# A change to a kernel

A Trainium2 kernel in raw Bass. Each change is traced through the code before it is run; then its result is given, and at the end why.

## The inputs

From the reference program:

~~~python
D_MODEL = 1024
BATCH = 1
SEQ = 1024
DEPTH = 1
DEC_BATCH = 8
DEC_SEQ = 1
PAST_LEN = 2048
PAGE_SIZE = 128
HEAD_DIM = 64
ROT_DIM = HEAD_DIM // 4
ROPE_THETA = 500000.0
A_HEADS = 8
A_KV_HEADS = 2
A_GROUP = A_HEADS // A_KV_HEADS
IDX_HEADS = 8
IDX_DIM = 32
IDX_ROT_DIM = IDX_DIM // 4
TOPK_MAX = 256
B_WINDOWS = (128, 512, 2048)
B_DILATIONS = (1, 4, 16)
B_GROUPS = 3
B_HPG = 4
B_HEADS = B_GROUPS * B_HPG
QBLK = 128
MOE_GROUPS = 4
EXPERTS_PER_GROUP = 4
N_EXPERTS = MOE_GROUPS * EXPERTS_PER_GROUP
TOP_IN_GROUP = 2
D_EXPERT = 256
ALPHA = (2.0 * DEPTH) ** 0.25
BETA = (8.0 * DEPTH) ** -0.25
LN_EPS = 1e-5
A_WIDTH = A_HEADS * HEAD_DIM
B_OUT_WIDTH = B_HPG * HEAD_DIM
IN_SIZES = (A_HEADS * HEAD_DIM, A_KV_HEADS * HEAD_DIM, A_KV_HEADS * HEAD_DIM,
            IDX_HEADS * IDX_DIM, IDX_DIM, IDX_HEADS,
            B_HEADS * HEAD_DIM, B_HEADS * HEAD_DIM, B_HEADS * HEAD_DIM,
            D_MODEL, D_MODEL)
IN_WIDTH = sum(IN_SIZES)
~~~

The reference program's inputs, by name, type and shape:

~~~text
x_prompt: float32 [1, 1024, 1024]
x_sample: float32 [8, 1, 1024]
cache_k: float32 [1, 160, 128, 2, 64]
cache_v: float32 [1, 160, 128, 2, 64]
cache_idx_k: float32 [1, 160, 128, 32]
state_win1: float32 [1, 8, 128, 2, 4, 64]
state_win2: float32 [1, 8, 512, 2, 4, 64]
state_win3: float32 [1, 8, 2048, 2, 4, 64]
page_table: int32 [8, 16]
c_prompt: float32 [1, 1024]
c_sample: float32 [8, 1024]
w_ada: float32 [1, 1024, 6144]
b_ada: float32 [1, 6144]
w_in: float32 [1, 1024, 5416]
w_up_a: float32 [1, 512, 1024]
w_up_b: float32 [1, 256, 1024]
w_o: float32 [1, 1024, 1024]
ln1_g: float32 [1, 1024]
ln1_b: float32 [1, 1024]
ln2_g: float32 [1, 1024]
ln2_b: float32 [1, 1024]
w_rg: float32 [1, 1024, 4]
b_rg: float32 [1, 4]
w_re: float32 [1, 1024, 16]
b_re: float32 [1, 16]
w1: float32 [1, 16, 1024, 256]
w3: float32 [1, 16, 1024, 256]
w2: float32 [1, 16, 256, 1024]
~~~

## The kernel

This version passes the check below. Parts that the changes do not touch are left out, as marked.

~~~python
import numpy as np
import concourse.bass as bass
from concourse import mybir
F32 = mybir.dt.float32
F32R = mybir.dt.float32r
BF16 = mybir.dt.bfloat16
I32 = mybir.dt.int32
ACT = mybir.ActivationFunctionType
ALU = mybir.AluOpType
AX = mybir.AxisListType
P = 128
D = 1024
KD = D // P
T = 1024
NT = T // P
NS = 8
# ... lines 17 to 36 left out
CA = 2 * AW + 40
# ... lines 38 to 43 left out
class Chain:
# ... lines 45 to 57 left out
    def leave(self, turns):
        assert self.n - self.start == self.steps, (self.n - self.start, self.steps)
        self.at, self.n = 0, self.start + turns * self.steps
class Arena:
    def __init__(self, nc):
        self.offsets = {}
        self.nc, self.off, self.end = nc, (nc.sbuf_base + 63) // 64 * 64, nc.sbuf_usable_end
    def __call__(self, name, shape, dt=F32):
        size = {F32: 4, F32R: 4, I32: 4, BF16: 2}[dt] * int(np.prod(shape[1:]))
        h = self.nc.alloc_sbuf_tensor_at(name, shape, dt, offset=self.off)
        self.offsets[name] = self.off
        self.off = (self.off + size + 63) // 64 * 64
        assert self.off <= self.end, (name, self.off - self.end)
        return h
    def rest(self, name, shape):
        return self.nc.alloc_sbuf_tensor_at(name + "_rest", shape, F32R, offset=self.offsets[name])
# ... lines 74 to 84 left out
def split(chain, vec, x, high, rest):
    chain.link(vec.tensor_copy(high, x))
    return vec.tensor_tensor(rest, x, high.bitcast(F32), ALU.subtract)
# ... lines 88 to 91 left out
def declare(nc, ins, outs):
# ... lines 93 to 100 left out
    k.sb = Arena(nc)
    sb = k.sb
# ... lines 103 to 124 left out
    k.mod_f = sb("mod_f", [P, 2 * KD, NS + 1])
# ... lines 126 to 135 left out
def place_sparse(k):
    sb = k.sb
# ... lines 138 to 143 left out
    k.xt_a = [sb(f"xt{u}", [P, KD, P]) for u in range(2)]
    k.ht_a = [sb(f"ht{u}", [P, KD, P]) for u in range(2)]
    sb.off = loads
# ... lines 147 to 156 left out
    k.w_b_hi0 = k.nc.alloc_sbuf_tensor_at("w_b_high_first", [P, KD, CB], F32R, offset=sb.offsets["w_b1"])
    k.w_b_hi = k.nc.alloc_sbuf_tensor_at("w_b_high_next", [P, KD, CB], F32R, offset=sb.offsets["w_b0"])
    k.w_b_lo = [sb.rest(f"w_b{g}", [P, KD, CB]) for g in range(BG)]
    k.iq_t = sb("iq_t", [P, 2, T])
    k.ik_t = sb("ik_t", [P, T])
# ... lines 162 to 166 left out
    here, sb.off = sb.off, k.hs_at
    k.hs = sb("hs_t", [P, KD, NS])
    sb.off = here
# ... lines 170 to 180 left out
def stage_modulation(k):
    nc, sb, ins = k.nc, k.sb, k.ins
    sb.off = k.mark_w_b
# ... lines 184 to 190 left out
    assert sb.off <= k.mark_index
# ... lines 192 to 201 left out
    with nc.Block(no_gpsimd_drain=True) as block:
# ... lines 203 to 215 left out
        def _(act):
# ... lines 217 to 220 left out
            for c in range(NCH):
# ... lines 222 to 224 left out
                nc.scalar.copy(quarters[c % 2][:], bank(k, c % 2)).then_inc(quarters_taken, 1)
# ... lines 226 to 249 left out
        def _(dve):
# ... lines 251 to 254 left out
            for c in range(NCH):
                dve.wait_ge(sum_done, c + 1)
                out = bank(k, 2 + c % 2)
                for j in range(4):
                    f = 4 * c + j
                    ins_ = dve.tensor_scalar(k.mod_f[:, f, :], out[:, j * 9:j * 9 + 9], bias_f[:, f:f + 1],
                                             1.0 if f >= KD else 0.0, ALU.add, ALU.add)
                ins_.then_inc(evac_done, 1)
    sb.off = k.after_w_a
# ... lines 264 to 271 left out
def stage_project_sparse(k):
    nc, sb, ins, outs = k.nc, k.sb, k.ins, k.outs
    xt, ht, w_a = k.xt_a, k.ht_a, k.w_a
    here, sb.off = sb.off, sb.offsets["w_b1"]
    w_hi = sb("w_a_high", [P, KD, CA], F32R)
    ht_hi = [sb(f"ht_high{u}", [P, KD, P], F32R) for u in range(2)]
    assert sb.off <= k.mark_b
    sb.off = here
    w_lo, ht_lo = sb.rest("w_a", [P, KD, CA]), [sb.rest(f"ht{u}", [P, KD, P]) for u in range(2)]
# ... lines 281 to 285 left out
    assert sb.off <= k.pages_at
    k.pages = nc.alloc_sbuf_tensor_at("page_list", [1, NS * NPG], I32, offset=k.pages_at)
    here, sb.off = sb.off, sb.offsets["w_b0"]
    k.kt_early = [sb(f"keys_t{h}", [P, NS, 256]) for h in range(EARLY_HALVES)]
    assert sb.off <= sb.offsets["w_b1"]
    sb.off = here
    k.early_at = sb.off
    pieces = [nc.alloc_sbuf_tensor_at("index_keys_t0", [P, 4, 512], F32, offset=sb.offsets["s_a"]), sb("index_keys_t1", [P, 2, 512]),
              nc.alloc_sbuf_tensor_at("index_keys_t2", [P, 2, 512], F32, offset=k.spare_at)]
    k.ikt_first = pieces[0]
    k.ikt = {b: pieces[p][:, i, :] for b, (p, i) in {0: (0, 0), 4: (0, 1), 1: (0, 2), 2: (0, 3), 3: (1, 0), 5: (1, 1), 6: (2, 0), 7: (2, 1)}.items()}
    ik_rows = sb("index_key_rows", [P, NS, 4], I32)
    ik_page, ik_part = sb("index_key_page", [P, NS, 4], I32), sb("index_key_part", [P, 1], I32)
    assert sb.off <= k.pages_at, (sb.off, k.pages_at)
    S = k.semaphore
# ... lines 301 to 303 left out
    h_raw, h_high, h_ready = S("ha_raw"), S("ha_high"), S("ha_ready")
# ... lines 305 to 314 left out
    with nc.Block(no_gpsimd_drain=True) as block:
        @block.sync
        def _(sp):
# ... lines 318 to 323 left out
            for n in range(NT):
                u = n % 2
                if n + 2 < NT:
                    sp.wait_ge(h_raw, n + 1)
                    sp.dma_start(xt[u][:].rearrange("p k t -> p (k t)"), ins["x_tiles"][n + 2]).then_inc(x_loaded[u], 16)
# ... lines 329 to 343 left out
        def _(pe):
            def products(n):
# ... lines 346 to 349 left out
                for chunks in (((0, 512), (512, 512)), ((1024, 40),)):
                    if len(chunks) == 1 and n == SAMPLES_AFTER + 1:
                        pe.wait_ge(ps_taken, 1)
                    for kk in range(KD):
                        if n == 0:
                            pe.wait_ge(w_rest, kk + 1)
                        for c, w in chunks:
                            out = bank(k, 3 * u + c // 512)
                            last = matmul_split(nc, out[:, 0:w], ht_hi[u][:, kk, :], ht_lo[u][:, kk, :], w_hi[:, kk, c:c + w],
# ... lines 359 to 392 left out
        def _(act):
            def high_part(n):
                act.wait_ge(h_raw, n + 1)
                nc.scalar.copy(ht_hi[n % 2][:], ht[n % 2][:]).then_inc(h_high, 1)
            def take_queries(n):
                act.wait_ge(trans_done, n + 1)
                nc.scalar.copy(k.q_t[:, :, n * P:(n + 1) * P], bank(k, 6).rearrange("p (g c) -> p g c", g=4)).then_inc(q_taken, 1)
            for kk in range(KD):
# ... lines 401 to 403 left out
                nc.scalar.copy(w_hi[:, kk, :], w_a[:, kk, :]).then_inc(w_high, 1)
            high_part(1)
            for n in range(NT):
# ... lines 407 to 413 left out
                nc.scalar.copy(pa[u][:, 512:1024], bank(k, 3 * u + 1))
                nc.scalar.copy(pa[u][:, 1024:1056], bank(k, 3 * u + 2)[:, 0:32])
# ... lines 416 to 422 left out
        def _(dve):
            ch = Chain(dve, dve_chain)
            sh, sc = k.mod_f[:, 0:KD, NS:NS + 1], k.mod_f[:, KD:2 * KD, NS:NS + 1]
            def modulate(n):
# ... lines 427 to 430 left out
                for kk in range(KD):
                    last = dve.tensor_scalar(ht[u][:, kk, :], xt[u][:, kk, :], sc[:, kk, :], sh[:, kk, :], ALU.mult, ALU.add)
                last.then_inc(h_raw, 1)
            def take_keys(n):
# ... lines 435 to 438 left out
                ch.do(dve.tensor_copy(k.iq_t[:, :, cols], src[:, P:3 * P].rearrange("p (g c) -> p g c", g=2)))
                dve.tensor_copy(k.ik_t[:, cols], src[:, 3 * P:4 * P]).then_inc(k_taken, 1)
# ... lines 441 to 446 left out
            def take_samples():
# ... lines 448 to 458 left out
                dve.sem_inc(ps_taken, 1)
# ... lines 460 to 463 left out
            for kk in range(KD):
                dve.wait_ge(w_high, kk + 1)
                dve.tensor_tensor(w_lo[:, kk, :], w_a[:, kk, :], w_hi[:, kk, :].bitcast(F32), ALU.subtract).then_inc(w_rest, 1)
            modulate(1)
            dve.wait_ge(k.const_sem, 2 * 16)
            ch.link(dve.tensor_tensor(k.hs[:], k.xs_t[:], k.mod_f[:, KD:2 * KD, 0:NS], ALU.mult))
            dve.tensor_tensor(k.hs[:], k.hs[:], k.mod_f[:, 0:KD, 0:NS], ALU.add).then_inc(hs_ready, 1)
# ... lines 471 to 483 left out
        def _(pool):
            def rest_part(n):
                pool.wait_ge(h_high, n + 1)
                pool.tensor_tensor(ht_lo[n % 2][:], ht[n % 2][:], ht_hi[n % 2][:].bitcast(F32), ALU.subtract).then_inc(h_ready, 1)
# ... lines 488 to 504 left out
    sb.off = k.mark_index
def stage_index_scores(k):
    nc, sb, ins = k.nc, k.sb, k.ins
    retire(k)
    here, sb.off = sb.off, sb.offsets["w_b2"]
    kt = k.kt_early + [sb(f"keys_t{h}", [P, NS, 256]) for h in (3, 4, 5)]
    assert sb.off <= k.mark_b
    sb.off = here
    relu = [nc.alloc_sbuf_tensor_at("relu0", [P, 4, T], F32, offset=sb.offsets["w_b1"]), sb("relu1", [P, 4, T])]
    kt.append(nc.alloc_sbuf_tensor_at("keys_t6", [P, NS, 256], F32, offset=sb.offsets["w_b1"] + 16 * T))
    kt.append(sb("keys_t7", [P, NS, 256]))
    k.xb_at = (sb.off + 1023) // 1024 * 1024
    k.xb = [nc.alloc_sbuf_tensor_at(f"xb{u}", [P, KD, P], F32, offset=k.xb_at + 4 * D * u) for u in range(2)]
    iq_rep = nc.alloc_sbuf_tensor_at("iq_rep", [NS, IH, 4, ID], F32, offset=k.xb_at)
    sb.off = k.xb_at + 2 * 4 * D
    iq_d = sb("iq_diag", [P, NS, 4, IH])
    q_z = sb("q_placed", [P, NS, 32])
    own_kt = sb("own_kt", [P, NS])
    emask, wmask = sb("head_mask", [NS, 2, P]), sb("sum_mask", [P, 2, 32])
    spread = sb("weights_spread", [NS, 2, P])
    weight, wsum = sb("head_weight", [P, 2]), sb("sum_weights", [P, 2, 32])
    rows32 = sb("slot_scores", [32, 512])
    own = sb("own_dots", [NS, IH, ID])
    own_sum, own_score = sb("own_sum", [NS, IH]), sb("own_score", [NS, 1])
    kt_rows, kt_page, kt_part = sb("key_rows", [P, 32], I32), sb("key_page", [P, 32], I32), sb("key_part", [P, 1], I32)
    assert sb.off <= k.early_at, (sb.off, k.early_at)
    S = k.semaphore
    dots_done, relu_done, relu_used, added = S("dots_done"), S("relu_done"), S("relu_used"), S("score_added")
# ... lines 533 to 539 stand in the diff
    own_done, own_taken = S("own_scores_done"), S("own_scores_taken")
    keys_done, keys_taken = S("key_scores"), S("key_scores_taken")
    ikd_done, ikd_relu, sum_done, sum_taken = S("index_dots"), S("index_dots_relu"), S("index_sums"), S("index_sums_taken")
    own_score_ready, scores_stored = S("own_score_ready"), S("slot_scores_stored")
    w_high, w_rest_done = S("w_b0_high"), S("w_b0_rest")
    dve_chain = S("dve_chain_i")
    chunks = {t: [(c, min(512, P * (t + 1) - c)) for c in range(0, P * (t + 1), 512)] for t in range(2, NT)}
    items = [(t, g, i) for t in range(2, NT) for g in range(2) for i in range(len(chunks[t]))]
    heads = [(t, g, r) for t in range(2, NT) for g in range(2) for r in range(4)]
    proj = k.proj_s
    def items_of(t):
        return [x for x in items if x[0] == t]
# ... lines 552 to 560 left out
    with nc.Block(no_gpsimd_drain=True) as block:
        @block.sync
        def _(sp):
# ... lines 564 to 579 left out
            for u in range(2):
                sp.dma_start(k.xb[u][:].rearrange("p k t -> p (k t)"), ins["x_tiles"][u]).then_inc(xb_loaded, 16)
            sp.dma_start(k.score_d[:, 0:PAST].rearrange("b (j c) -> b j c", j=4), rows32[:]).then_inc(scores_stored, 16)
            sp.wait_ge(scores_stored, 32)
            sp.wait_ge(xb_loaded, 32)
# ... lines 585 to 597 left out
        def _(pe):
            def place_free(before):
# ... lines 600 to 609 left out
                else:
                    pe.wait_ge(relu_done, items.index(before) + 1)
            def dots(what):
                t, g, i = what
                c, w = chunks[t][i]
                for r in range(4):
                    quarter = slice(32 * r, 32 * r + 32)
                    last = nc.tensor.matmul(psum(what, r)[:, 0:w], k.iq_t[quarter, g, t * P:(t + 1) * P], k.ik_t[quarter, c:c + w],
                                            start=True, stop=True)
                last.then_inc(dots_done, 1)
# ... lines 620 to 641 left out
            def keys(which):
                pe.wait_ge(queries_ready, 1)
                for h in range(4 * which, 4 * which + 4):
                    if h >= EARLY_HALVES:
                        pe.wait_ge(kt_loaded[h], 16 * 16)
                    out = place_of(f"keys{which}")[:, (h % 4) * 256:(h % 4 + 1) * 256]
# ... lines 648 to 677 left out
                    index_keys()
                elif what == "sums":
                    index_sums()
                else:
                    dots(what)
        @block.scalar
        def _(act):
            def rectify(what):
                t, g, i = what
                c, w = chunks[t][i]
                act.wait_ge(dots_done, items.index(what) + 1)
                if i == 0 and t >= 3:
# ... lines 690 to 695 stand in the diff
                    nc.scalar.activation(k.ikt_first[:, 0:2, :], place_of(what)[:, 0:1024].rearrange("p (b c) -> p b c", b=2), ACT.Relu)\
# ... lines 697 to 702 stand in the diff
                elif what not in ("queries", "own", "sums"):
                    rectify(what)
            act.wait_ge(w_loaded, 16)
            act.wait_ge(relu_used, heads.index((NT - 1, 0, 3)) + 1)
            for kk in range(KD):
                nc.scalar.copy(k.w_b_hi0[:, kk, :], k.w_b[0][:, kk, :]).then_inc(w_high, 1)
        @block.vector
        def _(dve):
            ch = Chain(dve, dve_chain)
            part = k.page_part[:].broadcast_to([P, NS])
            dve.scalar_tensor_tensor(k.runs[:], k.page_rows[:], float(PARTS), part, ALU.mult, ALU.add).then_inc(runs_ready, 1)
            dve.wait_ge(rows_loaded, 16 * 2)
# ... lines 715 to 728 left out
            def place():
# ... lines 730 to 742 left out
                dve.sem_inc(queries_ready, 1)
            def weigh():
# ... lines 745 to 747 left out
                dve.sem_inc(own_taken, 1)
# ... lines 749 to 754 left out
            for x, (t, g, r) in enumerate(heads):
# ... lines 756 to 758 left out
                dve.wait_ge(relu_done, items.index((t, g, len(chunks[t]) - 1)) + 1)
# ... lines 760 to 762 left out
                else:
                    dve.wait_ge(relu_used, x)
                    dve.scalar_tensor_tensor(acc, relu[g][:, r, 0:width], w, acc, ALU.mult, ALU.add).then_inc(relu_used, 1)
                if h == IH - 1:
                    dve.wait_ge(relu_used, x + 1)
                    dve.tensor_tensor(acc[:, width - P:width], acc[:, width - P:width], k.causal[:], ALU.add)\
                        .then_inc(added, 1)
                if t == 2 and h == 0:
                    prepare()
                if t == 3 and h == 3:
                    place()
                if t == 4 and h == 3:
# ... lines 775 to 780 stand in the diff
                    .then_inc(w_rest_done, 1)
# ... lines 782 to 787 stand in the diff
    nc, sb, ins, outs = k.nc, k.sb, k.ins, k.outs
    prefix = k.thresholds[:, 0:NT - 2]
    xt = k.xb
    ht = [sb(f"hb{u}", [P, KD, P]) for u in range(2)]
    ht_lo = [sb.rest(f"hb{u}", [P, KD, P]) for u in range(2)]
    ht_hi = [sb(f"hb_high{u}", [P, KD, P], F32R) for u in range(2)]
    pb = [sb(f"pb{u}", [P, 512]) for u in range(2)]
    qk_t = [sb(f"qkb_t{r}", [P, 4, P]) for r in range(3)]
    vb = [sb(f"vb{r}", [P, BH, HD]) for r in range(3)]
    probs = [sb("probs_b0", [P, BH, 2 * P])]
    part = [sb(f"part{u}", [P, 264]) for u in range(2)]
    tmp1 = sb("tmpb1", [P, 8, ROT])
    tmp2 = sb("tmpb2", [P, 8, ROT])
    assert sb.off <= k.xb_at
    sb.off = k.xb_at + 2 * 4 * D
# ... lines 803 to 809 left out
    w_hi = {0: k.w_b_hi0, 2: k.w_b_hi, 1: k.w_b_hi}
    w_lo = k.w_b_lo
    S = k.semaphore
    x_loaded = [S("xb_loaded0"), S("xb_loaded1")]
    k_stored = [S("kb_stored0"), S("kb_stored1")]
    v_stored = [S(f"vb_stored{r}") for r in range(3)]
    flash_stored = [S("part_stored0"), S("part_stored1")]
    h_raw, h_high, h_ready = S("hb_raw"), S("hb_high_ready"), S("hb_ready")
    w_reloaded, w_high, w_rest = S("w_b1_reloaded"), S("w_b_high"), S("w_b_rest")
    qk_done, v_done, qk_taken, v_taken = S("qkb_product"), S("vb_product"), S("qkb_taken"), S("vb_taken")
    rotated, trans_done, trans_taken = S("qkb_rotated"), S("qkb_transposed"), S("qkb_t_taken")
    s_done, max_done, exp_done, pt_done = S("sb_done"), S("maxb_done"), S("expb_done"), S("ptb_done")
# ... lines 822 to 830 stand in the diff
    LANE = CB // 4
    VS = PV[:, 256:256 + LANE]
    widths = [P * (t + 1) for t in range(2, NT)]
    tiles = [(g, t) for g in (0, 2, 1) for t in range(NT)]
    N = len(tiles)
    def has_left(n):
        g, t = tiles[n]
        return (g == 0 and t > 0) or (g == 1 and t % 2 == 1)
    def row_of(n):
        return tiles[n][0] * NT + tiles[n][1]
    lefts = [sum(has_left(m) for m in range(n)) for n in range(N + 1)]
    with nc.Block(no_gpsimd_drain=True) as block:
        @block.sync
        def _(sp):
            def load(n):
                sp.dma_start(xt[n % 2][:].rearrange("p k t -> p (k t)"), ins["x_tiles"][row_of(n)]).then_inc(x_loaded[n % 2], 16)
# ... lines 847 to 874 left out
        def _(pe):
            def products(n, out, first, last_col, kk):
                g, u = tiles[n][0], n % 2
                return matmul_split(nc, out, ht_hi[u][:, kk, :], ht_lo[u][:, kk, :], w_hi[g][:, kk, first:last_col],
# ... lines 879 to 932 left out
                        for q in range(4):
                            last = nc.tensor.matmul(VS[32 * q:32 * q + NS, :], k.hs[:, kk, :],
                                                    w[:, kk, q * LANE:(q + 1) * LANE].bitcast(F32),
                                                    start=kk == 0 and m == 0, stop=kk == KD - 1 and m == 1,
                                                    tile_position=(0, 32 * q), skip_group_check=True)
                last.then_inc(samples_done, 1)
            for n in range(N):
                change = n and n % NT == 0
                if change:
                    scores(n - 1)
                    values(n - 2)
                if n:
# ... lines 945 to 952 stand in the diff
                last.then_inc(qk_done, 1)
                if n >= 1 and not change:
                    scores(n - 1)
                if n >= 2 and not change:
                    values(n - 2)
                if n:
                    pe.wait_ge(v_taken, n)
                for kk in range(KD):
                    last = products(n, V[:, 0:256], 512, 768, kk)
                last.then_inc(v_done, 1)
                if n >= 1:
                    transposes_of_probs(n - 1)
# ... lines 965 to 975 left out
        def _(act):
            sh, sc = k.mod_f[:, 0:KD, NS:NS + 1], k.mod_f[:, KD:2 * KD, NS:NS + 1]
            def exps(n):
                w = 2 * P if has_left(n) else P
                act.wait_ge(max_done, n + 1)
                for h in range(BH):
                    at = (h % 2) * 512 + (h // 2) * w
                    last = nc.scalar.activation(probs[n % 2][:, h, 0:w], SC[:, at:at + w], ACT.Exp,
                                                bias=part[n % 2][:, 256 + h:257 + h], accum_out=part[n % 2][:, 260 + h:261 + h])
                last.then_inc(exp_done, 1)
            def take_probs(n):
                act.wait_ge(pt_done, n + 1)
                nc.scalar.copy(probs_t[n % 2][:, 0:4, :], PT[:, 0:512].rearrange("p (m c) -> p m c", c=P)).then_inc(pt_taken_a, 1)
            def modulate(n):
                if n >= 2:
                    act.wait_ge(x_loaded[n % 2], 16 * (n // 2))
                    act.wait_ge(v_done, n - 1)
                for kk in range(KD):
                    last = nc.scalar.activation(ht[n % 2][:, kk, :], xt[n % 2][:, kk, :], ACT.Identity,
                                                bias=sh[:, kk, :], scale=sc[:, kk, :])
                last.then_inc(h_raw, 1)
# ... lines 997 to 1010 stand in the diff
                if n and n % NT == 0:
                    g = tiles[n][0]
                    act.wait_ge(v_done, n)
                    act.wait_ge(w2_loaded if g == 2 else w_reloaded, 16)
                    for kk in range(KD):
                        nc.scalar.copy(w_hi[g][:, kk, :], k.w_b[g][:, kk, :]).then_inc(w_high, 1)
                act.wait_ge(qk_done, n + 1)
                if n >= 2:
                    act.wait_ge(k_stored[n % 2], 16 * (n // 2))
                nc.scalar.mul(pb[n % 2][:, 0:256], QK[:, 0:256], 0.125)
                nc.scalar.copy(pb[n % 2][:, 256:512], QK[:, 256:512]).then_inc(qk_taken, 1)
                if n >= 1:
# ... lines 1023 to 1026 left out
                nc.scalar.copy(vb[n % 3][:].rearrange("p h d -> p (h d)"), V[:, 0:256]).then_inc(v_taken, 1)
# ... lines 1028 to 1036 left out
        def _(pool):
            def rest_part(n):
                pool.wait_ge(h_high, n + 1)
                pool.tensor_tensor(ht_lo[n % 2][:], ht[n % 2][:], ht_hi[n % 2][:].bitcast(F32), ALU.subtract).then_inc(h_ready, 1)
            def copy_window(g, b, first, last):
                n = (WIN[g] - 1) * 512 // 16
                pool.dma_start(outs[f"win{g}_s"][b, first * n:last * n].rearrange("(a c) -> a c", c=n),
                               ins[f"win{g}"][b, 512 + first * n:512 + last * n].rearrange("(a c) -> a c", c=n)).then_inc(k.win_copied, 16)
            rest_part(1)
            for n in range(N):
                pool.wait_ge(rotated, n + 1)
                if n and n + 1 < N:
                    rest_part(n + 1)
                b, c = n // 3, n % 3
                copy_window(2, b, *((0, 6), (6, 11), (11, 16))[c])
                if c:
                    copy_window(2 - c, b, 0, 16)
        @block.vector
# ... lines 1055 to 1067 stand in the diff
            ch.link(dve.memset(bit[:], -1))
            ch.link(dve.tensor_tensor(level[:], prefix, bit[:].broadcast_to([P, NT - 2]), ALU.bitwise_xor))
            def search(turn):
                step, part_no = turn
                for j in (2 * part_no, 2 * part_no + 1):
                    w = widths[j]
                    ch.wait(1)
                    ch.do(dve.tensor_scalar(hits[j % 2][:, 0:w], k.scores[:, k.score_off[j]:k.score_off[j] + w],
                                            level[:, j:j + 1].bitcast(F32), 0.0, ALU.is_ge, ALU.add, accum_out=count[:, j:j + 1]))
                if part_no == 2:
                    ch.wait()
                    ch.link(dve.tensor_scalar(keep[:], count[:], float(TOPK), None, ALU.is_ge))
# ... lines 1080 to 1117 left out
            for n in range(N):
                if n and n % NT == 0:
                    g = tiles[n][0]
                    for kk in range(KD):
                        dve.wait_ge(w_high, (n // NT - 1) * KD + kk + 1)
                        dve.tensor_tensor(w_lo[g][:, kk, :], k.w_b[g][:, kk, :], w_hi[g][:, kk, :].bitcast(F32), ALU.subtract)\
# ... lines 1124 to 1128 left out
                dve.sem_inc(rotated, 1)
# ... lines 1130 to 1145 left out
    sb.off = k.mark_w_b
def stage_attend_prompt(k):
    nc, sb, ins, outs = k.nc, k.sb, k.ins, k.outs
# ... lines 1149 to 1160 left out
    bias = [sb(f"bias{u}", [P, T], BF16) for u in range(2)]
# ... lines 1162 to 1175 left out
    after, sb.off = sb.off, here
    parts = sb("parts", [P, BG, NT, 264])
    assert after <= sb.off
# ... lines 1179 to 1186 left out
    assert sb.off <= k.kw_at, (sb.off, k.kw_at)
    here, sb.off = sb.off, k.kw_at
    k.kw = [sb(f"k_window{g}", [P, NS, 2, P]) for g in range(BG)]
    sb.off = sb.offsets["scores"]
    k.vw = [sb(f"v_window{g}", [P, NS, 256]) for g in range(2)]
    assert sb.off <= k.end_sparse
    sb.off = here
    k.score_at = sb.offsets["above"]
    k.score = nc.alloc_sbuf_tensor_at("score_rows", [P, PAST + 1], F32, offset=k.score_at)
    assert k.score_at + 4 * (PAST + 1) <= sb.offsets["room"]
    S = k.semaphore
# ... lines 1198 to 1222 left out
    with nc.Block(no_gpsimd_drain=True) as block:
# ... lines 1224 to 1286 left out
        def _(pe):
            def scores(m):
# ... lines 1289 to 1295 left out
                for n in range(2):
                    if m:
                        pe.wait_ge(exp_done, 2 * m - 1 + n)
                    if t >= 2:
                        for c, w in chunks:
                            nc.tensor.matmul(SC[n][:, c:c + w], k.big[:], bias[t % 2][:, c:c + w], start=True, stop=False,
# ... lines 1302 to 1312 left out
            def transposes(m, which):
                t, g = pairs[m]
                pe.wait_ge(exp_done, 2 * m + 2)
                for i in which:
# ... lines 1317 to 1376 left out
        def _(act):
            def exps(m):
                t, g = pairs[m]
                width = P * (t + 1)
                for n in range(2):
# ... lines 1382 to 1385 left out
                    nc.scalar.activation(probs[m % 2][:, n, 0:width], SC[n][:, 0:width], ACT.Exp, bias=top[:, t, h:h + 1],
                                         accum_out=den[:, t, h:h + 1]).then_inc(exp_done, 1)
            def take_probs(m, which):
                if m >= 2:
                    act.wait_ge(pv_done, m - 1)
                for i in which:
# ... lines 1392 to 1394 left out
                    nc.scalar.copy(probs_t[m % 2][:, a:b, :], PT[n_group % 2][:, 0:(b - a) * P].rearrange("p (j c) -> p j c", c=P))\
                        .then_inc(pt_taken, 1)
            def take_spread(t):
# ... lines 1398 to 1400 left out
                nc.scalar.copy(spread[:], X.rearrange("p (g c) -> p g c", g=4)).then_inc(spread_taken, 1)
# ... lines 1402 to 1415 left out
        def _(dve):
# ... lines 1417 to 1436 left out
            def make_bias(t, part):
# ... lines 1438 to 1450 left out
                else:
# ... lines 1452 to 1454 left out
                    dve.scalar_tensor_tensor(bias[t % 2][:, 0:width], above[:, 0:width], -1.0, equal[:, 0:width], ALU.add, ALU.add)\
# ... lines 1456 to 1474 left out
            def merge(step):
                if step == 0:
# ... lines 1477 to 1479 left out
                    for g in range(BG):
                        last = dve.tensor_tensor(lift[:, g], low[:], m_of[g], ALU.subtract)
# ... lines 1482 to 1526 left out
            dve.sem_inc(level_final, 1)
# ... lines 1528 to 1536 left out
    sb.off = k.mark_attend
def stage_attend_samples(k):
    nc, sb, ins = k.nc, k.sb, k.ins
# ... lines 1540 to 1542 left out
    here, sb.off = sb.off, k.mark_sparse
# ... lines 1544 to 1547 left out
    assert sb.off <= sb.offsets["scores"]
    sb.off = here
# ... lines 1550 to 1556 left out
    assert sb.off <= k.score_at, (sb.off, k.score_at)
    sb.off = k.score_at
    probs_t = sb("probs_st", [P, RUN, P])
    sb.off = max(sb.off, k.score_at + 4 * W + 63) // 64 * 64
    vp = [sb(f"v_rows{b}", [P, RUN, P]) for b in range(NS)]
    q_z = sb("q_b_placed", [P, BG, 2, NS, 32])
    assert sb.off <= k.kw_at, (sb.off, k.kw_at)
    sb.off = k.kw_at
    probs_bt = sb("probs_sbt", [P, BG, P])
    yb_rows = sb("yb_rows_s", [P, 256])
    S = k.semaphore
# ... lines 1568 to 1582 left out
    with nc.Block(no_gpsimd_drain=True) as block:
# ... lines 1584 to 1661 left out
        def _(act):
            act.wait_ge(high_b_ready, 1)
            nc.scalar.activation(probs_b[:], B[2][:, 0:KB + BG], ACT.Exp, bias=high_b[:], accum_out=total_b[:]).then_inc(expb_done, 1)
            act.wait_ge(pbt_done, 1)
            nc.scalar.copy(probs_bt[:], B[3][:, 0:KB].rearrange("p (g c) -> p g c", g=BG)).then_inc(pbt_taken, 1)
            act.wait_ge(high_ready, 1)
            nc.scalar.activation(sa[:], sa[:], ACT.Exp, bias=high[:], accum_out=total[:]).then_inc(expa_done, 1)
            for n in range(RUN // 4):
                act.wait_ge(pt_done, n + 1)
                nc.scalar.copy(probs_t[:, 4 * n:4 * n + 4, :], PT[n % 2].rearrange("p (j c) -> p j c", c=P)).then_inc(pt_taken, 1)
        @block.vector
        def _(dve):
# ... lines 1674 to 1707 left out
            dve.sem_inc(yb_ready, 1)
# ... lines 1709 to 1723 left out
            dve.sem_inc(ya_ready, 1)
# ... lines 1725 to 1730 left out
    sb.off = k.mark_attend
def stage_mix(k):
    nc, sb, ins = k.nc, k.sb, k.ins
# ... lines 1734 to 1737 left out
    sb.off = k.mark_sparse
# ... lines 1739 to 1741 left out
    assert sb.off <= k.mark_w_b
    sb.off = k.mark_attend
# ... lines 1744 to 1746 left out
    first, second = sb.offsets["w_mix0"], sb.offsets["w_mix_high0"]
    k.w_o_at = [first, first + 8 * D, second, second + 8 * D]
    k.w_o_early = [nc.alloc_sbuf_tensor_at(f"w_o{kk}", [P, D], F32, offset=k.w_o_at[kk // 2 * 2] + 4 * D * (kk % 2)) for kk in range(4)]
    k.w_o_early_rest = [nc.alloc_sbuf_tensor_at(f"w_o{kk}_rest", [P, D], F32R, offset=k.w_o_at[kk // 2 * 2] + 4 * D * (kk % 2))
                        for kk in range(4)]
    slab_hi.append(sb("w_mix_high1", [P, 22, P], F32R))
    h_hi = sb("h_high", [P, KD, T + NS], F32R)
# ... lines 1754 to 1759 left out
    S = k.semaphore
    x_loaded, w_loaded = [S(f"xn_loaded{kk}") for kk in range(KD)], [S("w_mix_loaded0"), S("w_mix_loaded1")]
    high_ready, first_high, w_first = S("mix_high_ready"), S("mix_first_high"), S("w_mix_first_split")
# ... lines 1763 to 1768 left out
    with nc.Block(no_gpsimd_drain=True) as block:
# ... lines 1770 to 1812 left out
        def _(act):
            act.wait_ge(w_loaded[0], 16)
            nc.scalar.copy(slab_hi[0][:, 0:FIRST], slab[0][:, 0:FIRST]).then_inc(first_high, 1)
            for c in range(CH):
                cols, prompt = slice(c * W, (c + 1) * W), slice(c * W, min((c + 1) * W, T))
                for kk in range(KD):
                    if c == 0:
                        act.wait_ge(x_loaded[kk], 16)
                    nc.scalar.activation(h_t[:, kk, prompt], h_t[:, kk, prompt], ACT.Identity, bias=k.mod_f[:, kk, NS:NS + 1],
                                         scale=k.mod_f[:, KD + kk, NS:NS + 1]).then_inc(h_raw, 1)
# ... lines 1823 to 1825 left out
                    nc.scalar.copy(h_hi[:, kk, cols], h_t[:, kk, cols]).then_inc(high_ready, 1)
                nc.scalar.copy(ya_hi[:, :, cols], k.ya_t[:, :, cols]).then_inc(high_ready, 1)
                nc.scalar.copy(yb_hi[:, :, cols], k.yb_t[:, :, cols]).then_inc(high_ready, 1)
# ... lines 1829 to 1835 left out
        def _(dve):
            ch = Chain(dve, S("dve_chain_m"))
            dve.sem_inc(taken, 2)
            ch.link(dve.tensor_tensor(h_t[:, :, T:T + NS], k.xs_t[:], k.mod_f[:, KD:2 * KD, 0:NS], ALU.mult))
            dve.tensor_tensor(h_t[:, :, T:T + NS], h_t[:, :, T:T + NS], k.mod_f[:, 0:KD, 0:NS], ALU.add).then_inc(samples_ready, 1)
# ... lines 1841 to 1848 left out
            dve.wait_ge(first_high, 1)
            dve.tensor_tensor(slab_lo[0][:, 0:FIRST], slab[0][:, 0:FIRST], slab_hi[0][:, 0:FIRST].bitcast(F32), ALU.subtract)\
                .then_inc(w_first, 1)
            for c in range(CH):
                cols = slice(c * W, (c + 1) * W)
                for kk in range(KD):
                    dve.wait_ge(high_ready, c * (KD + 2) + kk + 1)
                    dve.tensor_tensor(h_lo[:, kk, cols], h_t[:, kk, cols], h_hi[:, kk, cols].bitcast(F32), ALU.subtract).then_inc(h_ready, 1)
# ... lines 1857 to 1859 left out
                dve.tensor_tensor(ya_lo[:, :, cols], k.ya_t[:, :, cols], ya_hi[:, :, cols].bitcast(F32), ALU.subtract).then_inc(y_split, 1)
                dve.wait_ge(high_ready, c * (KD + 2) + KD + 2)
                dve.tensor_tensor(yb_lo[:, :, cols], k.yb_t[:, :, cols], yb_hi[:, :, cols].bitcast(F32), ALU.subtract).then_inc(y_split, 1)
# ... lines 1863 to 1884 left out
    sb.off = k.mark_mix
def stage_out(k):
    nc, sb, ins = k.nc, k.sb, k.ins
    N = NT + 1
    EARLY = len(k.w_o_early)
    sb.off = k.mark_sparse
    w_hi = [sb(f"w_o_high{kk}", [P, D], F32R) for kk in range(KD)]
    assert sb.off <= k.w_o_at[0]
    sb.off = k.w_o_at[1]
# ... lines 1894 to 1897 left out
    assert sb.off <= k.w_o_at[2]
    sb.off = k.w_o_at[3]
    k.logits = sb("logits", [P, N, 4 + NE])
    k.eps = sb("eps", [P, 1])
    assert sb.off <= k.mark_w_b
    sb.off = k.mark_w_b
    xr, y, h2 = [[sb(f"{n}_row{u}", [P, D]) for u in range(2)] for n in ("x", "y", "h2")]
    assert sb.off <= k.mark_attend
    sb.off = k.mark_mix
# ... lines 1907 to 1913 left out
    S = k.semaphore
# ... lines 1915 to 1925 left out
    with nc.Block(no_gpsimd_drain=True) as block:
# ... lines 1927 to 1995 left out
        def _(act):
            def high_part(t):
                if t >= 2:
                    act.wait_ge(o_done, t - 1)
                nc.scalar.copy(mix_hi[t % 2][:], k.mix_t[:, :, t * P:(t + 1) * P]).then_inc(mix_high, 1)
            def normalize(t):
                n, u = rows(t), t % 2
                act.wait_ge(var_ready, t + 1)
                nc.scalar.activation(rstd[u][0:n, :], mom[u][0:n, 1:2], ACT.Sqrt, bias=k.eps[0:n, :]).then_inc(root_done, 1)
                act.wait_ge(norm_ready, t + 1)
                nc.scalar.activation(y[u][0:n, :], y[u][0:n, :], ACT.Identity, bias=shift[u][0:n, :], scale=rstd[u][0:n, :])\
                    .then_inc(z_done, 1)
            def take_transposed(t):
# ... lines 2009 to 2012 left out
                nc.scalar.copy(h2_t[:, :, 0:n], TRB.rearrange("p (a c) -> p a c", a=KD)[:, :, 0:n]).then_inc(t_taken, 1)
            high_part(0)
            for kk in range(KD):
                act.wait_ge(wo_loaded[kk], 16)
                nc.scalar.copy(w_hi[kk][:], w_o[kk][:]).then_inc(w_high, 1)
# ... lines 2018 to 2026 left out
        def _(dve):
            ch = Chain(dve, S("dve_chain_o"))
            def rest_part(t):
                dve.wait_ge(mix_high, t + 1)
                dve.tensor_tensor(mix_lo[t % 2][:], k.mix_t[:, :, t * P:(t + 1) * P], mix_hi[t % 2][:].bitcast(F32), ALU.subtract)\
# ... lines 2032 to 2055 left out
            def scale(t):
# ... lines 2057 to 2084 left out
            for kk in range(KD):
                dve.wait_ge(w_high, kk + 1)
                dve.tensor_tensor(w_lo[kk][:], w_o[kk][:], w_hi[kk][:].bitcast(F32), ALU.subtract).then_inc(w_rest, 1)
# ... lines 2088 to 2092 left out
            for t in range(N):
# ... lines 2094 to 2096 left out
                scale(t)
# ... lines 2098 to 2111 left out
    sb.off = k.mark_mix
# ... lines 2113 to 2117 left out
def stage_route(k):
    nc, sb, ins = k.nc, k.sb, k.ins
    A = NT + 1
    sb.off = k.mark_w_b
# ... lines 2122 to 2128 left out
    sb.off = k.mark_sparse
# ... lines 2130 to 2139 left out
    which = sb("which", [P, A])
# ... lines 2141 to 2143 left out
    before = sb("before", [P, A, NE])
# ... lines 2145 to 2153 left out
    assert sb.off <= k.w_o_at[3]
    sb.off = MOE_AT(k)
    k.w_moe = sb("w_moe", [P, MOE_RING * MOE_COLS])
    S = k.semaphore
# ... lines 2158 to 2165 left out
    with nc.Block(no_gpsimd_drain=True) as block:
# ... lines 2167 to 2197 left out
        def _(dve):
            ch = Chain(dve, S("dve_chain_r"))
            dve.wait_ge(first_loaded, 16)
            def one_hot(out, x, best, n):
                ch.link(dve.tensor_tensor(eq[:, :, 0:n], x, over(best, n), ALU.is_equal))
                ch.link(dve.tensor_tensor(eq[:, :, 0:n], eq[:, :, 0:n], first[:, 0:n].unsqueeze(1).broadcast_to([P, A, n]), ALU.mult))
                ch.link(dve.tensor_reduce(which[:], eq[:, :, 0:n], AX.X, ALU.max))
                ch.link(dve.tensor_tensor(out, eq[:, :, 0:n], over(which[:], n), ALU.is_equal))
            gl = k.logits[:, :, 0:4]
            ch.link(dve.tensor_reduce(gmax[:], gl, AX.X, ALU.max))
            dve.tensor_tensor(gd[:], gl, over(gmax[:], 4), ALU.subtract).then_inc(gd_ready, 1)
# ... lines 2209 to 2219 left out
            dve.tensor_tensor(diff[:], top[:, 1], top[:, 0], ALU.subtract).then_inc(diff_ready, 1)
# ... lines 2221 to 2246 left out
            ch.link(dve.tensor_tensor(base[:], bend[:], nb[:], ALU.subtract))
# ... lines 2248 to 2279 left out
    sb.off = k.mark_route
def stage_experts(k):
    nc, sb, ins = k.nc, k.sb, k.ins
# ... lines 2283 to 2285 left out
    sb.off = k.mark_sparse
# ... lines 2287 to 2293 left out
    assert sb.off <= k.w_o_at[3]
    sb.off = k.mark_route
    rows_hi, rows_lo = [[sb(f"moe_rows_{n}{u}", [P, KD, P], F32R) for u in range(2)] for n in ("high", "rest")]
    assert sb.off <= k.mark_attend
    k.slot_rows_d = nc.dram_tensor("slot_rows", [SLOTS, D], F32).ap()
    S = k.semaphore
# ... lines 2300 to 2307 left out
    with nc.Block(no_gpsimd_drain=True) as block:
# ... lines 2309 to 2332 left out
        def _(pool):
            def gather(j, u):
                pool.wait_ge(tokens_ready, j + 1)
                pool.sem_inc(turns, 1)
# ... lines 2337 to 2346 left out
        def _(pe):
# ... lines 2348 to 2383 left out
            pe.sem_inc(y_done, 2)
# ... lines 2385 to 2400 left out
        def _(act):
            act.sem_inc(y_a, 1)
# ... lines 2403 to 2407 left out
            def high_unit(j, c, at, first=False):
                if not first:
                    act.wait_ge(unit_used, UNITS * j - UNITS + c + 1)
                nc.scalar.copy(w_hi[:, c, :], w[:, bass.ds(at + c * UW, UW)]).then_inc(hi_ready, 1)
            def take_rows(j, u):
                for c in range(2):
                    act.wait_ge(xt_done, 2 * j + c + 1)
                    nc.scalar.copy(rows_hi[u][:, 4 * c:4 * c + 4, :], XT[:, c * 512:(c + 1) * 512].rearrange("p (a c) -> p a c", a=4))\
# ... lines 2416 to 2419 left out
            def take_act(j, u):
                act.wait_ge(at_done, j + 1)
                nc.scalar.copy(hid_t[u][:], AT[:, 0:256].rearrange("p (a c) -> p a c", a=2)).then_inc(at_taken, 1)
            def take_y(j, u, turn, at):
                act.wait_ge(y_done, j + 3)
                act.wait_ge(y_stored[u], 16 * turn + 16)
                nc.scalar.copy(yo[u][:, 0:512], Y[:, 0:512]).then_inc(y_a, 1)
# ... lines 2427 to 2438 left out
            for u in range(2):
                act.sem_inc(y_stored[u], 16)
# ... lines 2441 to 2462 left out
        def _(dve):
            ch = Chain(dve, S("dve_chain_e"))
            dve.sem_inc(y_v, 1)
# ... lines 2466 to 2470 left out
            def rest_unit(j, c, at):
                dve.wait_ge(hi_ready, UNITS * j + c + 1)
                dve.tensor_tensor(w_lo[:, c, :], w[:, bass.ds(at + c * UW, UW)], w_hi[:, c, :].bitcast(F32), ALU.subtract)\
                    .then_inc(lo_ready, 1)
            def take_rows(j, u, place=True):
                for c in range(2):
# ... lines 2477 to 2480 left out
                    dve.tensor_tensor(rows_lo[u][:, part, :], XT[:, c * 512:(c + 1) * 512].rearrange("p (a c) -> p a c", a=4),
                                      rows_hi[u][:, part, :].bitcast(F32), ALU.subtract).then_inc(xt_lo, 1)
# ... lines 2483 to 2516 left out
    sb.off = k.mark_route
def stage_combine(k):
    nc, sb, ins, outs = k.nc, k.sb, k.ins, k.outs
# ... lines 2520 to 2522 left out
    sb.off = k.mark_sparse
    g = [[sb(f"expert_row{c}{u}", [P, D]) for u in range(R)] for c in range(2)]
    out = [sb(f"y_out{u}", [P, D]) for u in range(V)]
    assert sb.off <= k.w_o_at[3]
    sb.off = k.mark_mix
    mod_s, mod_bc = sb("mod_s2", [NS, D]), sb("mod_bc2", [P, D])
    ln_g, ln_b = sb("ln2_g", [P, D]), sb("ln2_b", [P, D])
    copy, square = sb("y_copy", [P, D]), sb("y_squares", [P, D])
    weights = [sb(f"weights_spread2{c}", [P, N, P]) for c in range(2)]
    total, spread, rstd, shift = [[sb(f"{n}2{u}", [P, 1]) for u in range(2)] for n in ("row_sum", "square_sum", "rstd", "minus_mean")]
    S = k.semaphore
# ... lines 2534 to 2544 left out
    with nc.Block(no_gpsimd_drain=True) as block:
# ... lines 2546 to 2564 left out
        def _(pool):
# ... lines 2566 to 2575 left out
            def offset(i):
# ... lines 2577 to 2581 left out
            for i in range(N + 1):
                if i + R < N:
                    gather(i + R)
                if i >= 1 and by_pool(i - 1):
                    offset(i - 1)
# ... lines 2587 to 2603 left out
        def _(act):
# ... lines 2605 to 2609 left out
            def sum_row(i):
                n = rows(i)
                act.wait_ge(res_ready, i + 1)
                nc.scalar.activation(copy[0:n, :], psum(i), ACT.Identity, accum_out=total[i % 2][0:n, :]).then_inc(sum_ready, 1)
            def sum_squares(i):
                n = rows(i)
                act.wait_ge(mean_ready, i + 1)
                nc.scalar.activation(square[0:n, :], psum(i), ACT.Square, bias=shift[i % 2][0:n, :],
                                     accum_out=spread[i % 2][0:n, :]).then_inc(squared, 1)
                act.wait_ge(squared, i + 1)
                nc.scalar.activation(rstd[i % 2][0:n, :], spread[i % 2][0:n, :], ACT.Sqrt, bias=k.eps[0:n, :], scale=1.0 / D)\
# ... lines 2621 to 2827 left out
def kernel(**inputs):
    import concourse.bacc as bacc
    from concourse.bass_utils import run_bass_kernel_spmd
    ins = lay_out({name: np.asarray(a) for name, a in inputs.items()})
    ins = {name: np.ascontiguousarray(a) for name, a in ins.items()}
    nc = bacc.Bacc("TRN2", target_bir_lowering=False, num_devices=1)
    in_aps = {name: nc.dram_tensor(name, list(a.shape), mybir.dt.from_np(a.dtype), kind="ExternalInput").ap()
              for name, a in ins.items()}
    out_aps = {name: nc.dram_tensor(name, list(shape), F32, kind="ExternalOutput").ap() for name, shape in OUT_SHAPES.items()}
# ... lines 2837 to 2839 left out
~~~

## The check

Each version is built for the chip and then run in the instruction-level simulator with its race detector on. The run must end, and the outputs must be finite and agree with the reference within bounds. A version can fail by a data race, a semaphore race, a deadlock, NaN or inf, wrong values, a read of memory that it has not written, or a refusal by the build. The simulator fills memory that was never written with NaN and refuses most reads of bytes that still belong to an earlier tile.

## Change 1, to the kernel above

~~~diff
--- before.py
+++ after.py
@@ -533,7 +533,11 @@
     rows_loaded, masks_loaded, runs_ready, kt_rows_ready = S("key_pages_loaded"), S("index_masks_loaded"), S("runs_ready"), S("kt_rows_ready")
     kt_loaded = {h: S(f"keys_t_loaded{h}") for h in (3, 4, 5)}
     kt_loaded.update({h: k.pool_semaphore(f"keys_t_gathered{h}") for h in (6, 7)})
-    xb_loaded = S("xb_first_loaded")
+    xb_loaded, hb_raw, hb_high, hb_rest = S("xb_first_loaded"), S("hb_first_raw"), S("hb_first_high"), S("hb_first_rest")
+    hb0 = nc.alloc_sbuf_tensor_at("hb_first", [P, KD, P], F32, offset=sb.offsets["iq_t"])
+    hb0_hi = nc.alloc_sbuf_tensor_at("hb_first_high", [P, KD, P], F32R, offset=sb.offsets["ik_t"])
+    hb0_lo = nc.alloc_sbuf_tensor_at("hb_first_rest", [P, KD, P], F32R, offset=sb.offsets["iq_t"])
+    k.hb_first = hb0, hb0_hi, hb0_lo
     w_loaded = S("w_b0_loaded")
     cleared, rows_ready, rows_done, queries_ready = S("si_cleared"), S("si_rows_ready"), S("si_rows_transposed"), S("si_queries_ready")
     spread_ready, weight_done, wsum_ready = S("weights_spread_ready"), S("head_weight_done"), S("sum_weights_ready")
@@ -690,6 +694,15 @@
                     act.wait_ge(relu_used, heads.index((t - 1, g, 3)) + 1)
                 nc.scalar.activation(relu[g][:, :, c:c + w], place_of(what).rearrange("p (b c) -> p b c", b=4)[:, :, 0:w], ACT.Relu)\
                     .then_inc(relu_done, 1)
+            def first_tile():
+                act.wait_ge(dots_done, len(items))
+                act.wait_ge(xb_loaded, 32)
+                for kk in range(KD):
+                    last = nc.scalar.activation(hb0[:, kk, :], k.xb[0][:, kk, :], ACT.Identity, bias=k.mod_f[:, kk, NS:NS + 1],
+                                                scale=k.mod_f[:, KD + kk, NS:NS + 1])
+                last.then_inc(hb_raw, 1)
+                act.wait_ge(hb_raw, 1)
+                nc.scalar.copy(hb0_hi[:], hb0[:]).then_inc(hb_high, 1)
             for what in turns:
                 if what == "index":
                     act.wait_ge(ikd_done, 1)
@@ -697,6 +710,8 @@
                         .then_inc(ikd_relu, 1)
                 elif what in ("keys0", "keys1"):
                     which = int(what[-1])
+                    if which:
+                        first_tile()
                     act.wait_ge(keys_done, which + 1)
                     act.wait_ge(sum_done, 1)
                     nc.scalar.copy(k.sa[:, which * 1024:(which + 1) * 1024], place_of(what)[:, 0:1024]).then_inc(keys_taken, 1)
@@ -775,6 +790,8 @@
                     weigh()
                 if t == 5 and h == 3:
                     take_sums()
+            dve.wait_ge(hb_high, 1)
+            dve.tensor_tensor(hb0_lo[:], hb0[:], hb0_hi[:].bitcast(F32), ALU.subtract).then_inc(hb_rest, 1)
             for kk in range(KD):
                 dve.wait_ge(w_high, kk + 1)
                 dve.tensor_tensor(k.w_b_lo[0][:, kk, :], k.w_b[0][:, kk, :], k.w_b_hi0[:, kk, :].bitcast(F32), ALU.subtract)\
@@ -782,6 +799,7 @@
             dve.wait_ge(relu_used, len(heads))
             dve.wait_ge(runs_ready, 1)
             dve.wait_ge(w_rest_done, KD)
+            dve.wait_ge(hb_rest, 1)
     release_old(k)
     sb.off = k.mark_b
 def stage_dilated(k):
@@ -822,9 +840,8 @@
     pt_taken_a, pt_taken_v, pv_done, part_ready = S("ptb_taken_act"), S("ptb_taken_dve"), S("pvb_done"), S("part_ready")
     samples_done, samples_taken = S("samples_b_product"), S("samples_b_taken")
     w2_loaded = S("w_b2_loaded")
-    first_raw, second_raw = S("hb_first_raw"), S("hb_first_raw_dve")
-    first_high, first_rest = S("hb_first_high"), S("hb_first_rest")
-    HALF = KD // 2
+    assert (sb.offsets["hb0"], sb.offsets["hb_high0"]) == (sb.offsets["iq_t"], sb.offsets["ik_t"])
+    ht[0], ht_hi[0], ht_lo[0] = k.hb_first
     dve_chain = S("dve_chain_b")
     k.win_copied = k.pool_semaphore("windows_copied")
     QK, V, TR, SC, PT, PV = bank(k, 0), bank(k, 1), bank(k, 2), bank(k, 3, 2), bank(k, 5, 2), bank(k, 7)
@@ -945,8 +962,6 @@
                     pe.wait_ge(h_ready, n)
                     pe.wait_ge(qk_taken, n)
                 for kk in range(KD):
-                    if n == 0 and kk % HALF == 0:
-                        pe.wait_ge(first_rest, kk // HALF + 1)
                     if change:
                         pe.wait_ge(w_rest, (n // NT - 1) * KD + kk + 1)
                     last = products(n, QK, 0, 512, kk)
@@ -997,14 +1012,8 @@
             def high_part(n):
                 act.wait_ge(h_raw, n + 1)
                 nc.scalar.copy(ht_hi[n % 2][:], ht[n % 2][:]).then_inc(h_high, 1)
-            for kk in range(HALF):
-                last = nc.scalar.activation(ht[0][:, kk, :], xt[0][:, kk, :], ACT.Identity, bias=sh[:, kk, :], scale=sc[:, kk, :])
-            last.then_inc(first_raw, 1)
-            act.wait_ge(first_raw, 1)
-            nc.scalar.copy(ht_hi[0][:, 0:HALF], ht[0][:, 0:HALF]).then_inc(first_high, 1)
-            act.wait_ge(second_raw, 1)
             act.sem_inc(h_raw, 1)
-            nc.scalar.copy(ht_hi[0][:, HALF:KD], ht[0][:, HALF:KD]).then_inc(h_high, 1)
+            act.sem_inc(h_high, 1)
             modulate(1)
             high_part(1)
             for n in range(N):
@@ -1055,13 +1064,6 @@
         def _(dve):
             ch = Chain(dve, dve_chain)
             sh, sc = k.mod_f[:, 0:KD, NS:NS + 1], k.mod_f[:, KD:2 * KD, NS:NS + 1]
-            for kk in range(HALF, KD):
-                last = dve.tensor_scalar(ht[0][:, kk, :], xt[0][:, kk, :], sc[:, kk, :], sh[:, kk, :], ALU.mult, ALU.add)
-            last.then_inc(second_raw, 1)
-            dve.wait_ge(first_high, 1)
-            dve.tensor_tensor(ht_lo[0][:, 0:HALF], ht[0][:, 0:HALF], ht_hi[0][:, 0:HALF].bitcast(F32), ALU.subtract).then_inc(first_rest, 1)
-            dve.wait_ge(h_high, 1)
-            dve.tensor_tensor(ht_lo[0][:, HALF:KD], ht[0][:, HALF:KD], ht_hi[0][:, HALF:KD].bitcast(F32), ALU.subtract).then_inc(first_rest, 1)
             ch.do(dve.memset(prefix, -1))
             ch.do(dve.memset(count[:], 0.0))
             ch.do(dve.memset(keep[:], 0))
~~~

### Trace

1. Hunks in order.
 - Hunk 1 (stage_index_scores): new semaphores hb_raw, hb_high, hb_rest; new tensors hb0 and hb0_lo at the offset of iq_t, hb0_hi at that of ik_t; stored in k.hb_first.
 - Hunk 2: ACT helper `first_tile` (8 activations, one copy).
 - Hunk 3: ACT calls it when the turn is "keys1", before the wait on keys_done.
 - Hunk 4: DVE subtracts after the heads loop. Hunk 5: DVE waits for hb_rest at the block end.
 - Hunk 6 (stage_dilated): four semaphores and HALF go, an offset assert comes, and slot 0 of ht, ht_hi, ht_lo is replaced.
 - Hunk 7: PE loses the wait on first_rest. Hunk 8: ACT loses the first tile's work and gains `act.sem_inc(h_high, 1)`. Hunk 9: DVE loses its part.

2. Sizes. hb0, hb0_hi and hb0_lo are [128, 8, 128] of 4 bytes, 4096 bytes per partition each. iq_t is [P, 2, 1024], 8192 bytes, and ik_t is 4096. So hb0 covers the first half of iq_t and hb0_hi covers ik_t exactly. Neither reaches past its host tensor, and no arena total grows.

3. Does the assert hold? In stage_dilated sb.off starts at `sb.off = k.mark_b`; hb0 and hb1 take 4096 each, so hb_high0 lands at mark_b + 8192. In place_sparse iq_t (8192 bytes) is followed directly by ik_t, giving ik_t = iq_t + 8192. The difference agrees. That mark_b equals the offset of iq_t is set in a left-out line; `assert sb.off <= k.mark_b` after a tensor in the w_b2 area, and iq_t being the next printed placement after the w_b lines, fit it. The keys "hb0" and "hb_high0" are the names that the f-strings make. hb1 begins at iq_t + 4096, clear of hb0.

4. Could PE still be reading iq_t or ik_t when ACT writes? The reader is `dots`, which ends with `last.then_inc(dots_done, 1)` on the fourth row quarter. ACT does `act.wait_ge(dots_done, len(items))`, with one increment per item, so the full count needs the last item's group. Is one increment on the last of four row tiles enough? The Trainium skill's TensorE page states that matmuls start and complete in program order, even packed ones, and calls a single increment on the last sound. The earlier writers of iq_t and ik_t, in take_keys, ran in the previous block. Other turns (queries, own, index, sums) have bodies partly left out; the printed code shows no other read of these two tensors.

5. Is the source ready? xb[0] is loaded by `sp.dma_start(k.xb[u]...)` with 16 per DMA, two DMAs. ACT waits for 32, the total of both, so the shared semaphore cannot be satisfied early by a mix of partial completions. This matters because the skill's DMA page warns that increments of two DMAs in flight can fill each other's count; at the grand total that trap does not arise. iq_rep shares the bytes of xb[0] (8·4·32·4 = 4096), and its readers are ordered against the load by left-out SP lines, unchanged here. mod_f was finished in an earlier stage.

6. Can the new waits form a cycle? Every turn on ACT after "keys1" is delayed until all dots are done. Were several items placed after keys1 in `turns`, PE could need a place that ACT has not emptied. The list is in the left-out lines 552 to 560. Printed evidence: keys1 needs kt_loaded of 4 to 7, including the two late Pool gathers, and ACT already has `act.wait_ge(sum_done, 1)` there, so sums come earlier. If all items precede it, ACT has already passed every `dots_done` wait in rectify and the new wait is met at once. No printed line puts an item after it; this stays the open point.

7. Does xb_loaded depend on keys1? SP issues both xb loads before the store of rows32, which DVE fills by take_sums at t == 5, and the waits printed after are scores_stored and xb_loaded only. What stands before the loads at 564 to 579 is left out. A load of w_b0 over the early keys, if it waits for keys, would stand in those left-out lines, before the printed xb loads. No cycle is visible.

8. DVE: after 48 heads (six t, two g, four r) it waits for hb_high = 1. ACT reaches that before finishing keys1 and needs from DVE increments made earlier in the heads loop, relu_used among them. ACT's later wait, `relu_used, heads.index((NT - 1, 0, 3)) + 1`, is value 45-1 = 44, also from before. So DVE waiting on ACT closes no loop. After hb_high, DVE goes on to w_high, which ACT produces last.

9. Hazards inside the new chain. ACT activation to ACT copy: `act.wait_ge(hb_raw, 1)` stands between, incremented on the last of eight activations, and ACT is strict FIFO by the skill. Copy to DVE: hb_high is attached to the copy. DVE writes hb0_lo over hb0, element for element the same addresses, and the copy has already read hb0. End: `dve.wait_ge(hb_rest, 1)` covers the subtraction before the block closes; ACT's writes are covered through hb_high. All operands are SBUF; scale and bias are [P, 1] slices, `k.mod_f[:, KD + kk, NS:NS + 1]` and `k.mod_f[:, kk, NS:NS + 1]`, the scale and shift that `sc` and `sh` name.

10. Stage_dilated, PE at n = 0. The wait on first_rest is gone and `if n:` skips the h_ready wait. It reads ht_hi[0] and ht_lo[0], now hb0_hi and hb0_lo by `ht[0], ht_hi[0], ht_lo[0] = k.hb_first`; the tuple order hb0, hb0_hi, hb0_lo matches. They were written in the earlier block, so nothing unwritten is read.

11. Counts on h_raw and h_high. Two sem_incs bring both to 1. modulate(1) makes h_raw 2; high_part(1) waits for 2 and makes h_high 2. Pool's rest_part(1) waits for h_high ≥ 2, which needs both increments, and makes h_ready 1, the value PE wants at n = 1. At n = 2: modulate waits x_loaded[0] ≥ 16 and v_done ≥ 1, then h_raw 3, h_high 3, h_ready 2. At the last, n = 23: h_raw 24, h_ready 23, as PE asks.

12. Could the early h_raw let SP overwrite xt[0] too soon? Its reader, first_tile, finished in the previous block, so an early reload is harmless. The wait on h_high = 1 belonged to DVE and was removed. A correction to step 8: the index of (7, 0, 3) is 5·8 + 3 = 43, so the value is 44, as used.

13. Names. The removed semaphores first_raw, second_raw, first_high, first_rest and HALF have no printed use left. Three semaphores are added in one stage and four are removed in the next. The tensors and the semaphores hb_first_high and hb_first_rest share text; the Trainium skill does not say whether that matters, and no printed line ties the two.

14. Weighing. No race, wrong count or unwritten read was found. The riskiest new access is ACT's write of hb0 and hb0_hi over iq_t and ik_t, closed by `act.wait_ge(dots_done, len(items))`. The remaining doubt is a deadlock if items follow keys1 in the hidden turn list. The forecast is a pass.

Verdict before the run: it passes the check (chance of passing: 82 in 100).

### Result

The version passed the check.

## Why change 1 passed

A near version read memory that it had not written, or went out of bounds:

~~~text
RuntimeError: Attempt to read data for sbuf tensor hb_high0_3684 (id: 98) accessed memory that's potentially conflicting with
  - hb_first_high_2309 (line 538, 
~~~

From that version to this one:

~~~diff
--- before.py
+++ after.py
@@ -538,4 +538,5 @@
     hb0_hi = nc.alloc_sbuf_tensor_at("hb_first_high", [P, KD, P], F32R, offset=sb.offsets["ik_t"])
     hb0_lo = nc.alloc_sbuf_tensor_at("hb_first_rest", [P, KD, P], F32R, offset=sb.offsets["iq_t"])
+    k.hb_first = hb0, hb0_hi, hb0_lo
     w_loaded = S("w_b0_loaded")
     cleared, rows_ready, rows_done, queries_ready = S("si_cleared"), S("si_rows_ready"), S("si_rows_transposed"), S("si_queries_ready")
@@ -841,4 +842,5 @@
     w2_loaded = S("w_b2_loaded")
     assert (sb.offsets["hb0"], sb.offsets["hb_high0"]) == (sb.offsets["iq_t"], sb.offsets["ik_t"])
+    ht[0], ht_hi[0], ht_lo[0] = k.hb_first
     dve_chain = S("dve_chain_b")
     k.win_copied = k.pool_semaphore("windows_copied")
~~~

The tile is written in one stage under one set of tensors and read in the next. `first_tile` writes `hb0` and `hb0_hi`, and DVE writes `hb0_lo`, allocated as "hb_first", "hb_first_high" and "hb_first_rest". stage_dilated then allocates "hb0" and "hb_high0" at the same offsets, as its assert requires.

Equal addresses are not enough. By the message, a read through `hb_high0` of bytes held by `hb_first_high` is refused. The two lines that differ are `k.hb_first = hb0, hb0_hi, hb0_lo` and `ht[0], ht_hi[0], ht_lo[0] = k.hb_first`. With them, the matmuls at n = 0 read `ht_hi[0]` and `ht_lo[0]` through the handles that were written. The rule is the check's own, seen in the message.

The writes over `iq_t` and `ik_t` are held by `act.wait_ge(dots_done, len(items))`. The last matmul of an item carries the increment, and the Trainium skill's TensorE page says that matmuls complete in program order. `dve.wait_ge(hb_rest, 1)` ends the chain inside the first block, and the PE, which reads these tensors in the next block, has no wait at n = 0. Weakening either wait is not run.

On a chip. No chip run of this version is shown, and a pass in the simulator leaves that open.

The trace in hindsight. Step 10 decided it: the PE reads the handles stored in `k.hb_first`, in the right tuple order, and these are the handles written before. Steps 4, 9 and 11 closed the overwrite, the chain and the counts; the value 44 and h_ready 23 at n = 23 recount correctly. Step 3's base of `mark_b`, step 6's order of `turns`, step 7's unseen SP lines and its filling of rows32 by `take_sums`, and step 5's order for `iq_rep` rested on left-out lines. The run settles that the assert holds, that no deadlock came and that the shared names in step 13 did no harm.

To carry over. When work on a buffer moves into an earlier stage under a new tensor at the same offset, check that the later reads go through the handle that was written, because an assert on equal offsets does not satisfy this checker. Then check that the last reader of the overlaid tensors is waited for.
